# A change to a kernel

A Trainium2 kernel in raw Bass. Each change is traced through the code before it is run; then its result is given, and at the end why.

## The inputs

From the reference program:

~~~python
D_MODEL = 2048
BATCH = 1
SEQ = 256
DEPTH = 2
CTX_LEN = 256
GRID_W = 64
N_EVEN = (DEPTH + 1) // 2
N_ODD = DEPTH // 2
ADA_CHUNKS = 6
NORM_EPS = 1e-6
A_WIDTH = D_MODEL // 2
A_HEAD_DIM = 64
A_HEADS = A_WIDTH // (2 * A_HEAD_DIM)
ROPE_BASE = 10000.0
Q_BLOCK = 128
B_WIDTH = D_MODEL - A_WIDTH
B_HEAD_DIM = 64
B_HEADS = B_WIDTH // B_HEAD_DIM
DECAY_LORA = 64
ICLR_LORA = 64
GATE_LORA = 160
GN_EPS = 64e-5
B_COLS = 3 * B_WIDTH + 2 * DECAY_LORA + 2 * ICLR_LORA + GATE_LORA
IN_COLS = 3 * A_WIDTH + B_COLS
CONV_WIDTH = 31
CONV_CH = D_MODEL
D_FF = 4 * D_MODEL
kernel_name = 'hybrid_diffattn_rwkv7_conformer_dit'
~~~

The reference program's inputs, by name, type and shape:

~~~text
x: float32 [1, 256, 2048]
c: float32 [1, 2048]
ctx: float32 [1, 256, 2048]
c_ctx: float32 [2048]
ada_w: float32 [2, 2048, 12288]
ada_b: float32 [2, 12288]
norm1_g: float32 [2, 2048]
norm2_g: float32 [2, 2048]
mlp_w1: float32 [2, 2048, 8192]
mlp_w2: float32 [2, 8192, 2048]
mix_in_w: float32 [1, 2048, 6560]
mix_out_w: float32 [1, 2048, 2048]
q_norm_g: float32 [1, 64]
k_norm_g: float32 [1, 64]
lambda_q1: float32 [1, 64]
lambda_k1: float32 [1, 64]
lambda_q2: float32 [1, 64]
lambda_k2: float32 [1, 64]
subln_g: float32 [1, 128]
shift_mu: float32 [1, 3488]
decay_w0: float32 [1, 2, 1024]
decay_up: float32 [1, 2, 64, 1024]
iclr_a0: float32 [1, 2, 1024]
iclr_up: float32 [1, 2, 64, 1024]
gate_up: float32 [1, 160, 1024]
k_k: float32 [1, 1024]
k_a: float32 [1, 1024]
r_k: float32 [1, 16, 64]
gn_w: float32 [1, 1024]
gn_b: float32 [1, 1024]
conv_pw1_w: float32 [1, 2048, 4096]
conv_pw1_b: float32 [1, 4096]
conv_dw_w: float32 [1, 31, 2048]
conv_dw_b: float32 [1, 2048]
conv_ln_g: float32 [1, 2048]
conv_ln_b: float32 [1, 2048]
conv_pw2_w: float32 [1, 2048, 2048]
conv_pw2_b: float32 [1, 2048]
~~~

## The kernel

This version passes the check below. Parts that the changes do not touch are left out, as marked.

~~~python
from contextlib import ExitStack
import itertools
import numpy as np
import concourse.bass as bass
from concourse import mybir
ALU = mybir.AluOpType
ACT = mybir.ActivationFunctionType
F32 = mybir.dt.float32
F32R = mybir.dt.float32r
AX_X = mybir.AxisListType.X
P = 128
D = 2048
KT = D // P
SEQ = 256
TOK = 512
D_FF = 4 * D
NB = 512
CHUNK = 4
NCH = KT // CHUNK
AW = 1024
HEADS = 8
HD = 64
GRID_W = 64
IN_COLS = 6560
B0 = 3 * AW
B_COLS = IN_COLS - B0
WL0, AL0, GL0 = 3 * AW, 3 * AW + 128, 3 * AW + 256
GATE = 160
TAPS = 31
# ... lines 30 to 34 left out
LEVELS = 6
HB = P // 2
def shape_constants():
# ... lines 38 to 58 left out
    rows = SEQ // GRID_W
# ... lines 60 to 75 left out
        self.eng, self.sem, self.base, self.n = eng, sem, 0, 0
    def inc(self, ins):
        ins.then_inc(self.sem, 1)
        self.n += 1
# ... lines 80 to 92 left out
P0 = dict(n1g0=0, n1g1=16, n2g0=32, n2g1=48, dwb=64, lng=80, lnb=96)
P0_ROWS = 112
P1 = dict(pw1b=0, mu=32, a0=60, kk=76, ka=84, rk=92, gnw=100, gnb=108)
P1_ROWS = 116
# ... lines 97 to 104 stand in the diff
ADA_L, L_BUF = 16, 3
Q_AT = ADA_A
Q_ALL = Q_AT + ADA_T * HEADS
SCAN = [[0, 1, 2, 3], [1, 0, 3, 2]]
RW_DVE = 36
class Pass:
# ... lines 111 to 114 left out
    def ds(self, n, first=0):
        return bass.ds(self.reg * n + (self.off * n + first), n)
# ... lines 117 to 123 left out
        def sb(name, *shape, dt=F32):
            t[name] = s.enter_context(nc.sbuf_tensor("rw_" + name, list(shape), dt))
# ... lines 126 to 176 left out
        def sb(name, *shape, dt=F32):
            t[name] = s.enter_context(nc.sbuf_tensor("at_" + name, list(shape), dt))
# ... lines 179 to 190 left out
def build_trunk(nc, a, out):
    with ExitStack() as top:
        def sb(stack, name, shape, dt=F32):
            return stack.enter_context(nc.sbuf_tensor(name, shape, dt))
        def sem(name):
            return top.enter_context(nc.semaphore(name))
# ... lines 197 to 199 left out
        ps = top.enter_context(nc.psum_tensor("ps", [P, 8, NB], F32))
# ... lines 201 to 204 left out
        gate = sb(top, "gate", [P, D])
        tmpa = sb(top, "tmpa", [P, 2, NB])
        line = sb(top, "line", [P, 4, NB])
# ... lines 208 to 211 left out
        ident = sb(top, "ident_t", [P, P])
        ones = sb(top, "ones_t", [P, P])
        sel = sb(top, "sel_t", [P, 32])
# ... lines 215 to 219 left out
        dwc = sb(top, "dwc", [P, KT, TAPS])
        small = sb(top, "small", [P, 32])
        cvec = sb(top, "cvec", [P, 4, KT])
        epsc = sb(top, "epsc", [P, 2])
# ... lines 224 to 226 left out
        dwr = gate[0:TAPS, :]
        with ExitStack() as s:
            x4 = sb(s, "x4", [P, 4, D])
            xn4 = sb(s, "xn4", [P, 4, D])
        with ExitStack() as s:
# ... lines 232 to 235 left out
                mx_lo = sb(t, "mx_lo", [P, KT, TOK], F32R)
            with ExitStack() as t:
# ... lines 238 to 244 stand in the diff
            with ExitStack() as t:
                hT_hi = sb(t, "hT_hi", [P, KT, SEQ], F32R)
                hT_lo = sb(t, "hT_lo", [P, KT, SEQ], F32R)
                late = sb(t, "late", [P, NB])
            lpiece = [line[:, 2, :], line[:, 3, :], late[:, :]]
            lacc, lrow = line[:, 0:2, :], rdiag[:, 0, :]
# ... lines 251 to 256 stand in the diff
        table = lambda n: hbuf[:, 1, 2 * NB + n * P:2 * NB + (n + 1) * P].rearrange("p (t d) -> p t d", d=HD)
        cos_k, sin_k, cos_q, sin_q = table(0), table(1), table(2), table(3)
# ... lines 259 to 266 left out
        pe_chunk = sem("pe_chunk")
# ... lines 268 to 275 left out
        MIX_STEPS = ADA_M * KT
        macc_ok, mrow_ps, mrow_ok, mrow_st = sem("macc_ok"), sem("mrow_ps"), sem("mrow_ok"), sem("mrow_st")
# ... lines 278 to 287 stand in the diff
        mix_st = [sem(f"mix_st{b}") for b in range(4)]
        dve_s, act_s = sem("dve_steps"), sem("act_steps")
# ... lines 290 to 296 left out
        def weight_src(mat, col, n=NB, row=0):
            return mat[bass.ds(row, D), bass.ds(col, n)].rearrange("(k p) n -> p k n", p=P)
        def send(sp, src, n, before, between=None):
            for c in range(NCH):
# ... lines 301 to 307 left out
                sp.dma_start(raw[:, c, :, 0:n], src[:, c * CHUNK:(c + 1) * CHUNK, :]).then_inc(raw_in[c], 16)
# ... lines 309 to 320 left out
        def pe_ada_columns(pe, q):
            pe.wait_ge(ada_part, q + 1)
            if q >= 2 and q % 2 == 0:
                pe.wait_ge(cols_ok, q // 2)
# ... lines 325 to 328 left out
        def act_ada(act, layer, col, q, slot, stored, acc):
            act.wait_ge(pe_ada, q * 4 + 4)
            act.wait_ge(ada_st, stored)
            nc.scalar.activation(part[:, slot, :], ps[:, ADA_ACC[acc], :], ACT.Copy).then_inc(ada_part, 1)
            act.wait_ge(ada_part, q + 1)
            act.dma_start(mod_d[layer, :, bass.ds(col, NB)], part[0:P:32, slot, :]).then_inc(ada_st, 16)
        def act_split(act, m, b, n=NB, behind=None, chunks=range(NCH)):
            for c in chunks:
                act.wait_ge(raw_in[c], b * 16 + 16)
                if not (isinstance(m, int) and m == 0):
                    act.wait_ge(pe_chunk, m * 4 + (c - 3))
                nc.scalar.activation(split_hi[:, c, :, 0:n], raw[:, c, :, 0:n], ACT.Copy).then_inc(hi_done, 1)
                if behind:
                    behind(c)
# ... lines 343 to 349 left out
        def pe_product(pe, m, groups, before_chunk=None, bank_free=None):
            for c in range(NCH):
# ... lines 352 to 355 left out
                for g, (stationary, wc, x_hi, x_lo, dst, opens) in enumerate(groups):
                    if c == 0 and bank_free:
                        bank_free(g)
                    for kk in range(CHUNK):
                        k = c * CHUNK + kk
                        first, last = k == 0, k == KT - 1
# ... lines 362 to 366 left out
                        for i, (l, r) in enumerate(seq):
                            mm = pe.matmul(dst, l, r, start=(first and i == 0 and opens), stop=(last and i == 2),
                                           skip_group_check=True)
                mm.then_inc(pe_chunk, 1)
        def pe_joined(pe, m, base, before_chunk=None, bank_free=None):
            for c in range(NCH):
# ... lines 373 to 376 left out
                for j in range(4):
                    if c == 0 and j == 0:
                        bank_free()
                    for kk in range(CHUNK):
                        k = c * CHUNK + kk
                        both = xa[:, k, :, :].rearrange("p a t -> p (a t)")
                        pe.matmul(ps[:, base + j, :], split_hi[:, c, kk, j * P:(j + 1) * P], both, start=(k == 0), stop=False,
                                  skip_group_check=True)
# ... lines 385 to 387 left out
        def pe_transposes(pe, n0, src, tiles):
            per = NB // (tiles * P)
            for i in range(KT // per):
# ... lines 391 to 393 left out
                for j in range(per):
                    for t in range(tiles):
                        k = i * per + j
                        o = (j * tiles + t) * P
                        tr = pe.transpose(ps[:, n % 4, o:o + P], src[:, t, k * P:(k + 1) * P], ident[:, :])
                tr.then_inc(tr_ps, 1)
        def pe_first_turns(pe, k0, k1):
            for k in range(k0, k1):
                if k >= 4:
                    pe.wait_ge(xt_ok, k - 3)
                for t in range(4):
                    tr = pe.transpose(ps[:, k % 4, t * P:(t + 1) * P], xn4[:, t, k * P:(k + 1) * P], ident[:, :])
# ... lines 406 to 466 left out
        def act_deviation(act, steps, q):
            squares_at[q] = steps.base + steps.n
            act.wait_ge(norm_sum, q)
            nc.scalar.activation(small[:, 4:6], small[:, 0:2], ACT.Sqrt, scale=1.0 / D, bias=epsc[:, 0:1]).then_inc(norm_std, 1)
# ... lines 471 to 478 left out
        def dve_modulate(dve, n0, tiles, cols, hi, lo):
            per = NB // (tiles * P)
            nb = KT // per
            def low(i):
                n = n0 + i
                dve.wait_ge(tr_hi, n + 1)
                nc.vector.tensor_tensor(lo(i), tmpa[:, n % 2, :].rearrange("p (a t) -> p a t", a=per), hi(i),
                                        ALU.subtract).then_inc(tr_lo, 1)
# ... lines 487 to 500 left out
        def act_high(act, n0, tiles, hi):
            per = NB // (tiles * P)
            for i in range(KT // per):
                n = n0 + i
                act.wait_ge(tr_ts, n + 1)
                nc.scalar.activation(hi(i), tmpa[:, n % 2, :].rearrange("p (a t) -> p a t", a=per), ACT.Copy).then_inc(tr_hi, 1)
        def act_stats(act, q, x, xn, tiles):
# ... lines 508 to 511 left out
            nc.scalar.activation(small[:, 4:4 + tiles], small[:, 0:tiles], ACT.Sqrt, scale=1.0 / D,
                                 bias=epsc[:, 0:1]).then_inc(norm_std, 1)
# ... lines 514 to 516 left out
            for t in range(tiles):
                ins = nc.vector.tensor_scalar(xn[:, t, :], x[:, t, :], small[:, 8 + t:9 + t], None, ALU.mult)
            ins.then_inc(norm_xn, 1)
# ... lines 520 to 526 stand in the diff
            for o in range(2):
                for g in range(parts_of(layer, chunk + o)):
                    r0, col = 32 * g + 16 * o, (chunk + o) * D
                    pool.dma_start(mrow[r0:r0 + 16, m, :], rows_of(mod_d[layer, g, col:col + D])).then_inc(rows_in, 16)
        GATES = [(0, 2), (0, 5), (1, 2), (1, 5)]
        GATE_END = [sum(16 + 16 * parts_of(*x) for x in GATES[:n + 1]) for n in range(4)] + [0]
        def gate_bias(pool, l, c):
            pool.dma_start(gate[:, :], a["ada_b"][l:l + 1, c * D:(c + 1) * D].to_broadcast([P, D])).then_inc(gate_in, 16)
        def gate_part(pool, n, l, c, g):
# ... lines 536 to 538 left out
            pool.dma_start(gate[:, :], mod_d[l, g:g + 1, c * D:(c + 1) * D].to_broadcast([P, D]), accum_op=ALU.add).then_inc(gate_in, 16)
# ... lines 540 to 544 left out
        def mix_out(m):
# ... lines 546 to 550 left out
            for j in range(4):
                r0 = (m - 6) * NB + j * P
                rows = min(P, B_COLS - r0)
# ... lines 554 to 596 left out
        def piece_step(dve, n):
            b, k = divmod(n, KT)
            acc, scale = macc[b % 3], s32[:, k, 0:1]
# ... lines 600 to 660 left out
        def turn_rows(dve, steps, n):
            rows = turned_rows(n)
# ... lines 663 to 706 left out
        def col_of(name, i=0, n=1):
            if name in P0:
                return pcol[:, 0, P0[name] + i:P0[name] + i + n]
            return pcol[:, 1, P1[name] + i:P1[name] + i + n]
# ... lines 711 to 723 left out
        TRB = [3, 6, 0, 1, 3]
# ... lines 725 to 740 left out
        def rwkv_pool(pool, first):
            R = rw["rkv"]
# ... lines 743 to 783 left out
        def act_constant_loads(act):
            for n in ("tri", "blk", "smask", "lmask"):
                t = rw[n]
                dst = t[:, :] if n == "blk" else (t[:, :, :, :] if n == "lmask" else t[:, :, :])
                src = a[n]
                if n == "smask" or n == "tri":
                    src = src.rearrange("p (d n) -> p d n", d=2)
                if n == "lmask":
                    src = src.rearrange("p (l d n) -> p l d n", l=LEVELS, d=2)
                act.dma_start(dst, src).then_inc(rws["cst"], 16)
        def rwkv_act(act, steps, attention):
            W = rws
            four = lambda b: ps[:, b, :].rearrange("p (t s) -> p t s", t=4)
            def rates(x):
                act.wait_ge(W["k"], x.n(1, 1))
                nc.scalar.activation(rw["t12"][:, 0, :], rw["k"][:, :], ACT.Square, scale=rw["cur"][:, C_KK:C_KK + 1]).then_inc(W["sq"], 1)
                for d in range(2):
                    act.wait_ge(W["a_ps"], x.n(2, d + 3))
                    nc.scalar.activation(rw["a"][:, d, :], ps[:, prep_bank(x, d), :], ACT.Sigmoid,
                                         bias=rw["cur"][:, C_A0 + d:C_A0 + d + 1]).then_inc(W["a"], 1)
# ... lines 804 to 1242 left out
        def rwkv_pe(pe, attention):
            W = rws
            R = rw
# ... lines 1246 to 1272 left out
            def turn(x, n):
# ... lines 1274 to 1279 left out
                d, src = (n - 1) // 2, R["kh"] if n % 2 else R["bh"]
                for t in range(4):
                    tile = R["v"][:, t * P:(t + 1) * P] if n == 0 else src[:, d, t, :]
                    tr = pe.transpose(ps[:, TRB[n], t * P:(t + 1) * P], tile, ident[:, :])
# ... lines 1284 to 1333 left out
            def turn_last(x, b):
                pe.wait_ge(W["off_a"], x.n(6, 2))
                pe.wait_ge(W["mb"], x.n(NT_DVE, NT_DVE - 1 + b))
                for j in range(8):
                    for e in range(2):
                        h = own_half(e)
                        mm = pe.matmul(ps[h, MB[b], j * HB:(j + 1) * HB], R["mb"][h, b, j, :], ident[h, h], start=(j == 0), stop=True,
                                       skip_group_check=True)
# ... lines 1342 to 1363 left out
            def corner(x, b):
                pe.wait_ge(W["off_a"], x.n(6, 3 + b))
                pe.wait_ge(W["off_d"], x.n(6, 3 + 2 * b))
                for h in range(2):
                    for c in range(2):
                        for d in range(2):
                            q = own_half(d)
                            o = (2 * h + c) * HB
                            mm = pe.matmul(ps[q, GB[b], o:o + HB], R["zt"][q, b, 2 * h + c, :], R["gz"][q, b, 2 * h + c, :], start=False, stop=True,
                                           skip_group_check=True)
# ... lines 1374 to 1524 left out
        M_PW1 = M_MLP0 + 32
        M_PW2 = M_PW1 + 8
        M_MLP1 = M_PW2 + 4
        B_OFF = Q_ALL
        Q4 = D_FF // D
        ysp_hi, ysp_lo, rest_in = sem("ysp_hi"), sem("ysp_lo"), sem("rest_in")
        res_ps, res_add = sem("res_ps"), sem("res_add")
        act_ps = sem("act_ps")
        sum_ok, half_ok = sem("sum_ok"), sem("half_ok")
# ... lines 1534 to 1543 stand in the diff
        def token_groups(u, hi, lo, base=None):
            b = 2 * u if base is None else base
            return [(False, (0, NB), lambda k, t=t: hi[:, k, t * P:(t + 1) * P], lambda k, t=t: lo[:, k, t * P:(t + 1) * P],
# ... lines 1547 to 1558 left out
        def load_late(pool, n):
# ... lines 1560 to 1562 left out
            pool.dma_start(lpiece[n % L_BUF], ada_src(1, 2 * D + b * NB)[:, k, :]).then_inc(late_in[n % L_BUF], 16)
        def late_step(dve, n):
            b, k = divmod(n, KT)
            acc, scale = lacc[:, b % 2, :], cvec[:, 3, k:k + 1]
            dve.wait_ge(late_in[n % L_BUF], 16 * (n // L_BUF + 1))
            if k == 0:
                if b >= 2:
                    dve.wait_ge(mrow_ps, ADA_M + b - 1)
                nc.vector.tensor_scalar(acc, lpiece[n % L_BUF], scale, None, ALU.mult).then_inc(macc_ok, 1)
# ... lines 1572 to 1588 left out
        def late_rows(act, m, b):
# ... lines 1590 to 1592 left out
            nc.scalar.activation(lrow, ps[:, L_BANK[m % 8], 0:P], ACT.Copy).then_inc(mrow_ok, 1)
            act.wait_ge(mrow_ok, ADA_M + b + 1)
            store_rows(act, 1, 2 * D + b * NB, lrow).then_inc(mrow_st, 16)
        def sync_rest(sp):
            src = lambda m: ("product", m - 1)
# ... lines 1598 to 1606 left out
            for n in range(8):
                send(sp, weight_src(w["pw1"], n // 2 * NB + n % 2 * D), NB, src(M_PW1 + n))
            for n in range(4):
                send(sp, weight_src(w["pw2"], n * NB), NB, src(M_PW2 + n))
# ... lines 1611 to 1615 left out
        def pool_rest(pool):
# ... lines 1617 to 1619 left out
            pool.wait_ge(ysp_hi, 4)
            pool.wait_ge(ysp_lo, 4)
            pool.dma_start(hbuf[:, :, :], a["x"][0].rearrange("(t p) d -> p t d", p=P)).then_inc(rest_in, 16)
            pool.wait_ge(mrow_zero, 1)
            load_mod_rows(pool, 0, 0, 3)
            load_mod_rows(pool, 1, 1, 0)
# ... lines 1626 to 1636 stand in the diff
                if n == 4:
                    for b in range(L_BUF, ADA_L * KT):
                        load_late(pool, b)
                if n == 20:
                    for k in range(4):
                        pool.dma_start(line[0:1, k, :], a["conv_pw2_b"][:, k * NB:(k + 1) * NB]).then_inc(rest_in, 16)
                    pool.wait_ge(tr_ps, TR1 + 8)
                    for o in range(2):
                        pool.dma_start(rdiag[16 * o:16 * o + 16, 0, :], rows_of(mod_d[1, 0, (3 + o) * D:(4 + o) * D])).then_inc(rows_in, 16)
        def act_rest(act, steps):
            stage_end(act, 3)
            def rows_high(c):
                if c < 4:
                    nc.scalar.activation(xa_hi[:, 4 * c:4 * c + 4, :], yT[:, 4 * c:4 * c + 4, :], ACT.Copy).then_inc(ysp_hi, 1)
            rows_high(0)
            act_split(act, M_OUT, M_OUT + B_OFF, NB, lambda c: rows_high(c + 1))
# ... lines 1653 to 1661 left out
            def mlp_quarter(i, m0, abase, rbase, last, squares=False):
                for k in range(8):
                    m = i * 8 + (m0 + k)
                    if not (last and k == 7):
                        act_split(act, m + 1, m + (1 + B_OFF), NB,
# ... lines 1667 to 1670 left out
                    if k < 4:
                        act.wait_ge(pe_chunk, m * 4 + 4)
# ... lines 1673 to 1676 left out
                        nc.scalar.activation(quad(tmpa[:, :, :]), ps[:, UP[k]:UP[k] + 4, SEQ:NB], ACT.Copy).then_inc(half_ok, 1)
                        act.wait_ge(sq_ok, i * 4 + (abase + k + 1))
                        nc.scalar.activation(hT_hi[:, 4 * k:4 * k + 4, :], quad(tmpa[:, :, :]), ACT.Copy).then_inc(hact_hi, 1)
            norm(1, TR0, M_MLP0)
# ... lines 1681 to 1689 stand in the diff
                for j in range(4):
                    src = ps[:, 4 + 2 * (n % 2) + j // 2, (j % 2) * SEQ:(j % 2 + 1) * SEQ]
                    bias = col_of("pw1b", (n % 2) * KT + 4 * b + j)
                    if n % 2 == 0:
                        ins = nc.scalar.activation(quad(tmpa[:, :, :])[:, j, :], src, ACT.Identity, bias=bias)
# ... lines 1695 to 1719 stand in the diff
                    act_squares(act, steps, n - 1, 20 + n)
            norm(3, TR2, M_MLP1)
            for i in range(Q4):
                mlp_quarter(i, M_MLP1, 16, 24, i == Q4 - 1)
        def dve_rest(dve, steps):
# ... lines 1725 to 1731 stand in the diff
                for n, (name, o) in ((2, ("n2g0", 0)), (3, ("n1g1", 32))):
                    steps.inc(V.scalar_tensor_tensor(out=gcol[:, n, :], in0=mcol[:, o + 16:o + 32], scalar=1.0,
# ... lines 1734 to 1740 stand in the diff
            for c in range(4):
                dve.wait_ge(ysp_hi, c + 1)
                V.tensor_tensor(xa_lo[:, 4 * c:4 * c + 4, :], yT[:, 4 * c:4 * c + 4, :], xa_hi[:, 4 * c:4 * c + 4, :],
                                ALU.subtract).then_inc(ysp_lo, 1)
                dve_split_chunk(dve, M_OUT, c)
            def residual(m, k, bank=None):
                dve.wait_ge(pe_chunk, m * 4 + 4)
                cols = slice(k * NB, (k + 1) * NB)
                gb = gate[:, cols].rearrange("p (o n) -> p o n", o=1).to_broadcast([P, 2, NB])
                b = 2 * (k % 2) if bank is None else bank
                V.tensor_tensor(tmpa[:, :, :], ps[:, b:b + 2, :], gb, ALU.mult).then_inc(res_ps, 1)
            def add(k, count):
                cols = slice(k * NB, (k + 1) * NB)
                dve.wait_ge(res_ps, count)
                V.tensor_tensor(hbuf[:, :, cols], hbuf[:, :, cols], tmpa[:, :, :], ALU.add).then_inc(res_add, 1)
                dve.wait_ge(res_add, count)
# ... lines 1757 to 1766 left out
            def mlp_quarter(i, m0, abase, rbase, last):
                for k in range(8):
# ... lines 1769 to 1774 left out
                    if k < 4:
# ... lines 1776 to 1782 left out
                        V.tensor_tensor(hT_lo[:, 4 * k:4 * k + 4, :], quad(tmpa[:, :, :]), hT_hi[:, 4 * k:4 * k + 4, :],
                                        ALU.subtract).then_inc(hact_lo, 1)
# ... lines 1785 to 1806 left out
            steps.inc(V.memset(gpad[:, :, 0:PADW], 0.0))
            steps.link(V.memset(gpad[:, :, PADW + SEQ:], 0.0))
            done = {}
            def tap(f, t):
                x, wt = gpad[:, f, t:t + SEQ], dwc[:, f, t:t + 1]
                if t == 0:
                    ins = V.tensor_scalar(cu[:, f, :], x, wt, col_of("dwb", f), ALU.mult, ALU.add)
                else:
                    dve.wait_ge(steps.sem, done[f])
                    ins = V.scalar_tensor_tensor(out=cu[:, f, :], in0=x, scalar=wt, in1=cu[:, f, :], op0=ALU.mult, op1=ALU.add)
                steps.inc(ins)
                done[f] = steps.base + steps.n
            def convolved():
                steps.wait()
                V.tensor_copy(small[:, 16:17], small[:, 17:18]).then_inc(conv_ok, 1)
            def gate_block(b):
                dve.wait_ge(act_ps, 2 * b + 2)
# ... lines 1824 to 1834 stand in the diff
                    gate_block(n // 2 - 1)
                for c in range(NCH):
                    dve_split_chunk(dve, M_PW1 + n + 1, c)
                    if n >= 2:
# ... lines 1839 to 1854 stand in the diff
            group = lambda p: cu[:, 4 * p:4 * p + 4, :]
            for p in range(6):
                if p < 4:
                    steps.link(V.tensor_tensor(group(p), group(p), bcast(tmpa[:, 0, SEQ:2 * SEQ]), ALU.mult))
                    for f in range(4 * p, 4 * p + 4):
                        ins = V.tensor_scalar(cu[:, f, :], cu[:, f, :], col_of("lng", f), col_of("lnb", f), ALU.mult, ALU.add)
                    ins.then_inc(un_ok, 1)
                if 1 <= p < 5:
                    dve.wait_ge(un_ok, p)
# ... lines 1864 to 1872 stand in the diff
                residual(M_PW2 + n, n)
                add(n, 20 + n + 1)
# ... lines 1875 to 1879 left out
        def pe_rest(pe):
# ... lines 1881 to 1884 left out
            for e in range(4):
                def ready(c, e=e):
                    if e == 0:
                        pe.wait_ge(ysp_hi, c + 1)
                        pe.wait_ge(ysp_lo, c + 1)
# ... lines 1890 to 1903 left out
            def mlp(m0, abase, rbase, tr0):
                for i in range(Q4):
                    for k in range(8):
# ... lines 1907 to 1921 left out
                        def ready(c, i=i, k=k, r=r):
                            if r == 0:
                                normed(tr0, c)
                            elif k == 4:
# ... lines 1926 to 1937 left out
            for n in range(8):
                def free(n=n):
# ... lines 1940 to 1970 stand in the diff
                    if c == 0:
                        if n >= 2:
                            pe.wait_ge(res_ps, 20 + n - 1)
                        else:
                            pe.wait_ge(act_ps, 8)
# ... lines 1976 to 1988 stand in the diff
        @block.sync
        def _(sp):
            sp.dma_start(cvec[:, 0, :], a["c"].rearrange("a (p k) -> p (a k)", k=KT)).then_inc(cv_in, 16)
            sp.dma_start(cvec[:, 1, :], a["c_ctx"].rearrange("(p k) -> p k", k=KT)).then_inc(cv_in, 16)
            sp.dma_start(ident[:, :], a["ident"]).then_inc(cst_in, 16)
            sp.dma_start(sel[:, :], a["sel"]).then_inc(cst_in, 16)
# ... lines 1995 to 1998 left out
            for m in range(MIX_M):
                n = min(NB, IN_COLS - m * NB)
                def pieces(c, m=m):
                    if m == 1 and c == 0:
                        sp.wait_ge(tr_lo, 16)
                        sp.wait_ge(col_ps, ADA_A)
                        sp.wait_ge(pt_ok, 1)
# ... lines 2006 to 2021 left out
        def _(pool):
            pool.wait_ge(init_done, 1)
            rows = [(0, "n1g0", a["norm1_g"][0]), (0, "n1g1", a["norm1_g"][1]), (0, "n2g0", a["norm2_g"][0]),
# ... lines 2025 to 2036 left out
            for src, dst in ((a["cos"], cos_k), (a["sin"], sin_k)):
                pool.dma_start(dst, src.rearrange("p (a n) -> p a n", a=4)[:, 0:2, 0:HD]).then_inc(at_cst, 16)
# ... lines 2039 to 2066 left out
        def _(act):
# ... lines 2068 to 2114 left out
            A = at
# ... lines 2116 to 2124 left out
            def exponentials(i, ns):
                for n in ns:
# ... lines 2127 to 2129 left out
                    nc.scalar.activation(A["e"][:, n, :], ps[:, SC_BANKS[n], :], ACT.Exp, scale=HD ** -0.5,
                                         bias=A["st"][:, 28 + n:29 + n], accum_out=A["st"][:, 32 + n:33 + n]).then_inc(at_e, 1)
# ... lines 2132 to 2141 left out
            def root(i):
# ... lines 2143 to 2145 left out
                nc.scalar.activation(A["st"][:, 46:48], A["st"][:, 40:42], ACT.Sqrt, scale=1.0 / P, bias=epsc[:, 0:1]).then_inc(at_std2, 1)
# ... lines 2147 to 2177 left out
        def _(dve):
            steps = Steps(dve, dve_s)
            steps.inc(nc.vector.memset(s32[:, :, :], 0.0))
            steps.inc(nc.vector.memset(ones[:, :], 1.0))
            steps.inc(nc.vector.memset(epsc[:, 0:1], NORM_EPS))
            steps.inc(nc.vector.memset(epsc[:, 1:2], GN_EPS))
# ... lines 2184 to 2186 left out
            dve.wait_ge(cv_in, 32)
            for i in range(2):
                nc.vector.tensor_tensor(s32[:, :, i], cvec[:, i, :], cvec[:, 2 + i, :], ALU.mult).then_inc(s_ready, 1)
# ... lines 2190 to 2196 stand in the diff
            steps.link(nc.vector.tensor_copy(dwc[:, :, :], ps[:, 7, 0:KT * TAPS].rearrange("p (k t) -> p k t", t=TAPS)))
            nc.vector.tensor_copy(small[:, 31:32], small[:, 30:31]).then_inc(pt_ok, 1)
# ... lines 2199 to 2212 left out
            for m in range(MIX_M):
# ... lines 2214 to 2229 left out
                dve.wait_ge(pe_chunk, 4 * m + 4)
# ... lines 2231 to 2237 left out
            nc.vector.memset(line[:, 0, 0:3 * P], 0.0).then_inc(mrow_zero, 1)
            A = at
# ... lines 2240 to 2311 left out
        def _(pe):
# ... lines 2313 to 2315 left out
            for q in range(ADA_A):
                for c in range(NCH):
                    pe_ada_chunk(pe, q, q, c, q % 2, q - 1 if q >= 2 else None)
                if q == 1:
                    pe.wait_ge(rows_in, 16 * 19)
                    pe.transpose(ps[:, 6, 0:P0_ROWS], prow[0][0:P0_ROWS, :], ident[0:P0_ROWS, 0:P0_ROWS])
                    pe.transpose(ps[:, 6, P0_ROWS:P0_ROWS + P1_ROWS], prow[1][0:P1_ROWS, :], ident[0:P1_ROWS, 0:P1_ROWS])
                    for l in range(2):
                        o = P0_ROWS + P1_ROWS + 96 * l
# ... lines 2325 to 2331 stand in the diff
                    pe_first_turns(pe, *((0, 4), (4, 10), (10, 16))[q - 1])
                if q >= 1:
                    pe_ada_columns(pe, q - 1)
            pe_ada_columns(pe, ADA_A - 1)
            for m in range(MIX_M):
                gs = mix_groups(m)
                banks = [b for b, *_ in mix_out(m)]
                def bank_free(g, m=m, banks=banks):
# ... lines 2340 to 2343 left out
                    elif m == 1:
                        pe.wait_ge(ada_part, ADA_A)
                        pe.wait_ge(tr_ts, 16)
                    elif m > 1:
# ... lines 2348 to 2359 left out
            A = at
            def turned(i):
# ... lines 2362 to 2371 left out
                for t in range(4):
                    tr = pe.transpose(ps[:, 0, t * P:(t + 1) * P], k[:, t, :], ident[:, :])
                tr.then_inc(at_tp, 1)
                for t in range(2):
                    tr = pe.transpose(ps[:, 1, t * P:(t + 1) * P], q[:, t, :], ident[:, :])
                tr.then_inc(at_tp, 1)
# ... lines 2378 to 2387 left out
            def maps_turned(i):
                for t in range(2):
                    pe.wait_ge(at_p, i * 2 + (t + 1))
                    for k in range(4):
                        tr = pe.transpose(ps[:, k // 2, (k % 2) * SEQ + t * P:(k % 2) * SEQ + (t + 1) * P],
# ... lines 2393 to 2405 left out
            def outputs_turned(i):
                pe.wait_ge(at_on, i + 1)
                for t in range(2):
                    tr = pe.transpose(ps[:, 5, SEQ + t * P:SEQ + (t + 1) * P], A["on"][:, t, :], ident[:, :])
# ... lines 2410 to 2455 left out
~~~

## The check

Each version is built for the chip and then run in the instruction-level simulator with its race detector on. The run must end, and the outputs must be finite and agree with the reference within bounds. A version can fail by a data race, a semaphore race, a deadlock, NaN or inf, wrong values, a read of memory that it has not written, or a refusal by the build. The simulator fills memory that was never written with NaN and refuses most reads of bytes that still belong to an earlier tile.

## Change 1, to the kernel above

~~~diff
--- before.py
+++ after.py
@@ -97,8 +97,9 @@
 (C_MR, C_MK, C_MV, C_A0, C_A1, C_KK, C_KA, C_RK, C_GW, C_GB) = range(10)
 C_HR, C_OR, C_OKA = 10, 13, 16
 C_N = 17
-PE_F = 5
-DIAG_SLOTS = 6
+PE_F = 8
+PE_EARLY = 6
+TAP_GROUPS = (TAPS + 3) // 4
 MIX_M = 13
 ADA_A, ADA_T = 8, 1
 ADA_M, M_BUF = 16, 6
@@ -238,7 +239,8 @@
                 under_hi = sb(t, "under_hi", [P, KT, TOK])
                 xT = sb(t, "xT", [P, KT, TOK])
             with ExitStack() as t:
-                diag = sb(t, "diag", [P, DIAG_SLOTS, PE_F, P])
+                wtap_late = sb(t, "wtap_late", [P, PE_F - PE_EARLY, 4 * SEQ])
+                quarters = sb(t, "quarters", [P, 2, 4, SEQ])
             xa = sb(s, "xa", [P, KT, 2, SEQ], F32R)
             xa_hi, xa_lo = xa[:, :, 0, :], xa[:, :, 1, :]
             rdiag = sb(s, "rdiag", [P, 2, P])
@@ -251,6 +253,11 @@
             with ExitStack() as t:
                 gpad = sb(t, "gpad", [P, KT, SEQ + 2 * PADW])
                 cu = sb(t, "cu", [P, KT, SEQ])
+            flat_of = lambda x: x.rearrange("p f t -> p (f t)")
+            wtap_at = ([flat_of(cu[:, KT - PE_F:KT - PE_F + 4, :]), flat_of(cu[:, KT - 4:KT, :]), gate[:, 0:4 * SEQ], gate[:, 4 * SEQ:8 * SEQ],
+                        line[:, 0:2, :].rearrange("p b n -> p (b n)"), line[:, 2:4, :].rearrange("p b n -> p (b n)")]
+                       + [wtap_late[:, n, :] for n in range(PE_F - PE_EARLY)])
+            wtap = [x[:, 0:TAPS * 32].rearrange("p (t c) -> p t c", c=32) for x in wtap_at]
         rw, at = rwkv_memory(nc)
         stage = hbuf[:, 0, :].rearrange("p (b n) -> p b n", n=NB)
         turn = hbuf[:, 1, 0:2 * NB].rearrange("p (s n) -> p s n", n=NB)
@@ -278,10 +285,11 @@
         COLS = P0_ROWS + P1_ROWS + 2 * 96
         cst_in, cv_in, rows_in, x_in = sem("cst_in"), sem("cv_in"), sem("rows_in"), sem("x_in")
         init_done, sig_done, s_ready = sem("init_done"), sem("sig_done"), sem("s_ready")
-        pt_ps, pt_ok = sem("pt_ps"), sem("pt_ok")
+        pt_ok = sem("pt_ok")
         xt_ok = sem("xt_ok")
         ADA_ORDER = [0, 4, 1, 5, 2, 6, 3, 7]
-        mt_ps, cols_ok = sem("mt_ps"), sem("cols_ok")
+        turned_ps, cols_ok = sem("turned_ps"), sem("cols_ok")
+        PARAMETERS, MOD_ROWS, LAST_ROWS = 1, 2, 3
         norm_std, norm_xn, tr_ps, tr_ts, tr_hi, tr_lo = (sem(n) for n in ("norm_std", "norm_xn", "tr_ps", "tr_ts", "tr_hi", "tr_lo"))
         norm_sq, norm_sum = sem("norm_sq"), sem("norm_sum")
         mix_ev_a, mix_ev_d = sem("mix_ev_a"), sem("mix_ev_d")
@@ -520,7 +528,7 @@
         def mod_columns(pe, n):
             for m in range(n):
                 mm = pe.matmul(ps[:, 6, 32 * m:32 * m + 32], mrow[:, m, :], sel[:, :], start=True, stop=True)
-            mm.then_inc(mt_ps, 1)
+            mm.then_inc(turned_ps, 1)
         def parts_of(layer, chunk):
             return 4 if (layer, chunk) in PARTED else 1
         def load_mod_rows(pool, m, layer, chunk):
@@ -1534,10 +1542,12 @@
         sq_ok, hact_hi, hact_lo = sem("sq_ok"), sem("hact_hi"), sem("hact_lo")
         UP = [4, 0, 4, 0]
         DOWN = [4, 6, 0, 2]
-        glu_ok, conv_ok, mean_ps, cen_ok, csq_ok, var_ps2, cstd_ok = (sem(n) for n in (
-            "glu_ok", "conv_ok", "mean_ps", "cen_ok", "csq_ok", "var_ps2", "cstd_ok"))
-        un_ok, sgm_ok, sil_ok, un_hi, un_lo = (sem(n) for n in ("un_ok", "sgm_ok", "sil_ok", "un_hi", "un_lo"))
-        diag_a, diag_used = sem("diag_a"), sem("diag_used")
+        glu_ok, conv_ok, ln_ps, ln_ev, cen_ok, csq_ok, cstd_ok = (sem(n) for n in (
+            "glu_ok", "conv_ok", "ln_ps", "ln_ev", "cen_ok", "csq_ok", "cstd_ok"))
+        un_ok, sgm_ok, sil_ok = (sem(n) for n in ("un_ok", "sgm_ok", "sil_ok"))
+        YSP = 4
+        tap_w, tap_ps, tap_ev, tap_sum, tap_out = (sem(n) for n in ("tap_w", "tap_ps", "tap_ev", "tap_sum", "tap_out"))
+        MEAN_PART, MEAN, VAR_PART, VAR = 1, 2, 3, 4
         MROW_LOADS = sum(parts_of(l, c + o) for l, c in ((0, 3), (1, 0)) for o in range(2))
         TR0, TR1, TR2 = 16, 24, 32
         quad = lambda x: x.rearrange("p a (b t) -> p (a b) t", t=SEQ)
@@ -1626,11 +1636,12 @@
             for j, (n, (l, c)) in enumerate(((4, (0, 5)), (20, (1, 2)), (24, (1, 5)))):
                 pool.wait_ge(res_add, n)
                 if n == 4:
-                    pool.wait_ge(mt_ps, 1)
+                    pool.wait_ge(turned_ps, MOD_ROWS)
                     for b in range(L_BUF):
                         load_late(pool, b)
                 if n == 20:
                     pool.wait_ge(mrow_st, 16 * (ADA_M + ADA_L))
+                    pool.wait_ge(tap_ps, PE_EARLY)
                 gate_bias(pool, l, c)
                 for g in range(parts_of(l, c)):
                     gate_part(pool, j + 1, l, c, g)
@@ -1681,9 +1692,15 @@
             for i in range(Q4):
                 mlp_quarter(i, M_MLP0, 0, 4, False, True)
             norm(2, TR1, M_PW1)
+            def tap_weights(f, taps):
+                for t in taps:
+                    ins = nc.scalar.activation(wtap[f][:, t, :], sel[:, :], ACT.Copy, scale=dwc[:, KT - PE_F + f, t:t + 1])
+                    if t == TAPS - 1:
+                        ins.then_inc(tap_w, 1)
             for n in range(8):
                 m, b = M_PW1 + n, n // 2
-                act_split(act, m + 1, m + 1 + B_OFF)
+                act_split(act, m + 1, m + 1 + B_OFF, NB,
+                          (lambda c, f=n - 1: tap_weights(f, range(8 * c, min(8 * c + 8, TAPS)))) if 1 <= n <= PE_EARLY else None)
                 act.wait_ge(pe_chunk, 4 * m + 4)
                 if n % 2 == 0 and b:
                     act.wait_ge(glu_ok, b)
@@ -1695,25 +1712,40 @@
                     else:
                         ins = nc.scalar.activation(gpad[:, 4 * b + j, PADW:PADW + SEQ], src, ACT.Sigmoid, bias=bias)
                 ins.then_inc(act_ps, 1)
-            act.wait_ge(pe_chunk, 4 * (M_PW1 + 8))
-            for t in range(TAPS):
-                if t >= DIAG_SLOTS:
-                    act.wait_ge(diag_used, t - DIAG_SLOTS + 1)
-                for j in range(PE_F):
-                    ins = nc.scalar.activation(diag[:, t % DIAG_SLOTS, j, :], ident[:, :], ACT.Copy, scale=dwc[:, KT - PE_F + j, t:t + 1])
-                ins.then_inc(diag_a, 1)
+            def tap_quarters(f):
+                act.wait_ge(tap_ps, f + 1)
+                if f >= 2:
+                    act.wait_ge(tap_sum, f - 1)
+                h = f % 2 * SEQ
+                nc.scalar.activation(quarters[:, f % 2, :, :], ps[:, 0:4, h:h + SEQ], ACT.Copy).then_inc(tap_ev, 1)
+            def tap_output(f):
+                act.wait_ge(tap_sum, f + 1)
+                nc.scalar.activation(cu[:, KT - PE_F + f, :], ps[:, 4, f % 2 * SEQ:(f % 2 + 1) * SEQ], ACT.Identity,
+                                     bias=col_of("dwb", KT - PE_F + f)).then_inc(tap_out, 1)
+            late_taps = [(f, t) for f in range(PE_EARLY, PE_F) for t in range(TAPS)]
+            for f in range(PE_F):
+                tap_quarters(f)
+                for g, t in late_taps[11 * f:11 * f + 11]:
+                    tap_weights(g, [t])
+                if f:
+                    tap_output(f - 1)
+            tap_output(PE_F - 1)
+            act.wait_ge(ln_ps, MEAN_PART)
+            nc.scalar.activation(tmpa[:, 1, 0:SEQ], ps[:, 6, 0:SEQ], ACT.Copy, scale=1.0 / 32).then_inc(ln_ev, 1)
             for p in range(4):
                 act.wait_ge(cen_ok, p + 1)
                 nc.scalar.activation(gpad[:, 4 * p:4 * p + 4, 0:SEQ], cu[:, 4 * p:4 * p + 4, :], ACT.Square).then_inc(csq_ok, 1)
-            act.wait_ge(var_ps2, 1)
-            nc.scalar.activation(tmpa[:, 0, 0:SEQ], ps[:, 7, 0:SEQ], ACT.Sqrt, scale=1.0 / D, bias=epsc[:, 0:1]).then_inc(cstd_ok, 1)
+            act.wait_ge(ln_ps, VAR_PART)
+            nc.scalar.activation(tmpa[:, 1, SEQ:2 * SEQ], ps[:, 7, 0:SEQ], ACT.Copy, scale=1.0 / 32).then_inc(ln_ev, 1)
+            act.wait_ge(ln_ps, VAR)
+            nc.scalar.activation(tmpa[:, 0, 0:SEQ], ps[:, 7, SEQ:2 * SEQ], ACT.Sqrt, scale=1.0 / D, bias=epsc[:, 0:1]).then_inc(cstd_ok, 1)
             for p in range(5):
                 if p < 4:
                     act.wait_ge(un_ok, p + 1)
                     nc.scalar.activation(gpad[:, 4 * p:4 * p + 4, 0:SEQ], cu[:, 4 * p:4 * p + 4, :], ACT.Sigmoid).then_inc(sgm_ok, 1)
                 if p:
                     act.wait_ge(sil_ok, p)
-                    nc.scalar.activation(xa_hi[:, 4 * p - 4:4 * p, :], cu[:, 4 * p - 4:4 * p, :], ACT.Copy).then_inc(un_hi, 1)
+                    nc.scalar.activation(xa_hi[:, 4 * p - 4:4 * p, :], cu[:, 4 * p - 4:4 * p, :], ACT.Copy).then_inc(ysp_hi, 1)
             for n in range(4):
                 act_split(act, M_PW2 + n + 1, M_PW2 + n + 1 + B_OFF, chunks=HELD if n == 3 else range(NCH))
                 if n:
@@ -1725,7 +1757,7 @@
             V = nc.vector
             stage_end(dve, 3)
             def modulation_columns():
-                dve.wait_ge(mt_ps, 1)
+                dve.wait_ge(turned_ps, MOD_ROWS)
                 for m, (l, o) in enumerate(((0, 48), (1, 0))):
                     steps.inc(V.tensor_tensor(mcol[:, 32 * m:32 * m + 32], ps[:, 6, 32 * m:32 * m + 32], bcol[:, l, o:o + 32], ALU.add))
                 steps.wait()
@@ -1734,7 +1766,7 @@
                                                      in1=col_of(name, 0, KT), op0=ALU.add, op1=ALU.mult))
                 steps.wait()
             def last_modulation_columns():
-                dve.wait_ge(mt_ps, 2)
+                dve.wait_ge(turned_ps, LAST_ROWS)
                 steps.link(V.tensor_tensor(mcol[:, 64:96], ps[:, 6, 0:32], bcol[:, 1, 48:80], ALU.add))
                 steps.link(V.scalar_tensor_tensor(out=gcol[:, 4, :], in0=mcol[:, 80:96], scalar=1.0,
                                                   in1=col_of("n2g1", 0, KT), op0=ALU.add, op1=ALU.mult))
@@ -1824,11 +1856,11 @@
                 g = gpad[:, 4 * b:4 * b + 4, PADW:PADW + SEQ]
                 V.tensor_tensor(g, g, quad(tmpa[:, :, :]), ALU.mult).then_inc(glu_ok, 1)
                 dve.wait_ge(glu_ok, b + 1)
-            order = iter([(f, t) for fs in (range(0, 4), range(4, 8), range(8, KT - PE_F)) for t in range(TAPS) for f in fs])
+            order = iter([(f, t) for fs in (range(0, 4), range(4, KT - PE_F)) for t in range(TAPS) for f in fs])
             def taps(count):
                 for f, t in itertools.islice(order, count):
                     tap(f, t)
-                    if t == TAPS - 1 and f in (3, 7, KT - PE_F - 1):
+                    if t == TAPS - 1 and f in (3, KT - PE_F - 1):
                         convolved()
             for n in range(8):
                 if n >= 2 and n % 2 == 0:
@@ -1839,16 +1871,11 @@
                         taps(7)
             gate_block(3)
             taps(TAPS * KT)
-            dve.wait_ge(diag_used, TAPS)
-            for j in range(PE_F):
-                f = KT - PE_F + j
-                steps.inc(V.tensor_scalar(cu[:, f, :], ps[:, j // 2, (j % 2) * SEQ:(j % 2 + 1) * SEQ], col_of("dwb", f), None, ALU.add))
-            convolved()
             bcast = lambda x: x.rearrange("p (o t) -> p o t", o=1).to_broadcast([P, 4, SEQ])
-            dve.wait_ge(mean_ps, 1)
+            dve.wait_ge(ln_ps, MEAN)
             for p in range(4):
                 c4 = cu[:, 4 * p:4 * p + 4, :]
-                V.scalar_tensor_tensor(out=c4, in0=bcast(ps[:, 6, 0:SEQ]), scalar=-1.0 / D, in1=c4, op0=ALU.mult, op1=ALU.add).then_inc(cen_ok, 1)
+                V.scalar_tensor_tensor(out=c4, in0=bcast(ps[:, 6, SEQ:2 * SEQ]), scalar=-1.0 / D, in1=c4, op0=ALU.mult, op1=ALU.add).then_inc(cen_ok, 1)
             dve.wait_ge(cstd_ok, 1)
             steps.link(V.reciprocal(tmpa[:, 0, SEQ:2 * SEQ], tmpa[:, 0, 0:SEQ]))
             dve.wait_ge(cen_ok, 4)
@@ -1864,9 +1891,9 @@
                     dve.wait_ge(sgm_ok, p)
                     V.tensor_tensor(group(p - 1), group(p - 1), gpad[:, 4 * p - 4:4 * p, 0:SEQ], ALU.mult).then_inc(sil_ok, 1)
                 if p >= 2:
-                    dve.wait_ge(un_hi, p - 1)
+                    dve.wait_ge(ysp_hi, YSP + p - 1)
                     V.tensor_tensor(xa_lo[:, 4 * p - 8:4 * p - 4, :], group(p - 2), xa_hi[:, 4 * p - 8:4 * p - 4, :],
-                                    ALU.subtract).then_inc(un_lo, 1)
+                                    ALU.subtract).then_inc(ysp_lo, 1)
             dve.wait_ge(gate_in, GATE_END[2])
             for n in range(4):
                 dve_split(dve, M_PW2 + n + 1, HELD if n == 3 else range(NCH))
@@ -1940,31 +1967,59 @@
                     if n >= 2:
                         pe.wait_ge(act_ps, n - 1)
                 pe_product(pe, M_PW1 + n, feature_groups(2 + n % 2, xa_hi, xa_lo), (lambda c: normed(TR1, c)) if n == 0 else None, two(free))
-            pe.wait_ge(glu_ok, 4)
-            pe.wait_ge(act_ps, 8)
-            def mean_of(fs, count):
-                pe.wait_ge(conv_ok, count)
-                for f in fs:
-                    mm = pe.matmul(ps[:, 6, 0:SEQ], ones[:, :], cu[:, f, :], start=(f == 0), stop=(f == KT - 1))
+            def tapped(f):
+                pe.wait_ge(tap_w, f + 1)
+                pe.wait_ge(glu_ok, (KT - PE_F + f) // 4 + 1)
+                if f >= 2:
+                    pe.wait_ge(tap_ev, f - 1)
+                h = f % 2 * SEQ
+                for i in range(TAP_GROUPS):
+                    for r in range(4):
+                        rows = slice(32 * r, 32 * r + 32)
+                        for c in range(4):
+                            t = 4 * i + (c - r) % 4
+                            if t < TAPS:
+                                mm = pe.matmul(ps[32 * c:32 * c + 32, r, h:h + SEQ], wtap[f][rows, t, :], gpad[rows, KT - PE_F + f, t:t + SEQ],
+                                               start=(i == 0), stop=(t + 4 >= TAPS), skip_group_check=True)
+                mm.then_inc(tap_ps, 1)
+            def quarters_summed(f):
+                pe.wait_ge(tap_ev, f + 1)
+                if f == 0:
+                    pe.wait_ge(act_ps, 8)
+                if f >= 2:
+                    pe.wait_ge(tap_out, f - 1)
+                for r in range(4):
+                    mm = pe.matmul(ps[32 * r:32 * r + 32, 4, f % 2 * SEQ:(f % 2 + 1) * SEQ], sel[:, :], quarters[:, f % 2, r, :], start=True, stop=True,
+                                   skip_group_check=True)
+                mm.then_inc(tap_sum, 1)
+            def column_sums(bank, src, b, first, last):
+                for g in range(4):
+                    mm = pe.matmul(ps[32 * g:32 * g + 32, bank, 0:SEQ], ones[:, 0:32], src(4 * b + g), start=first, stop=last, skip_group_check=True)
                 return mm
-            for t in range(TAPS):
-                pe.wait_ge(diag_a, t + 1)
-                for j in range(PE_F):
-                    mm = pe.matmul(ps[:, j // 2, (j % 2) * SEQ:(j % 2 + 1) * SEQ], diag[:, t % DIAG_SLOTS, j, :], gpad[:, KT - PE_F + j, t:t + SEQ],
-                                   start=(t == 0 and j % 2 == 0), stop=(t == TAPS - 1), skip_group_check=True)
-                mm.then_inc(diag_used, 1)
-                if t == 1:
-                    mean_of(range(0, 4), 1)
-                if t == 24:
-                    mean_of(range(4, 8), 2)
-            mean_of(range(8, KT - PE_F), 3)
-            mm = mean_of(range(KT - PE_F, KT), 4)
-            mm.then_inc(mean_ps, 1)
+            channels = lambda f: cu[:, f, :]
+            for f in range(PE_F):
+                tapped(f)
+                if f:
+                    quarters_summed(f - 1)
+                if f == 1:
+                    pe.wait_ge(conv_ok, 1)
+                    column_sums(6, channels, 0, True, False)
+                if f == 6:
+                    pe.wait_ge(tap_out, 4)
+                    column_sums(6, channels, 2, False, False)
+            quarters_summed(PE_F - 1)
+            pe.wait_ge(conv_ok, 2)
+            column_sums(6, channels, 1, False, False)
+            pe.wait_ge(tap_out, PE_F)
+            column_sums(6, channels, 3, False, True).then_inc(ln_ps, 1)
+            pe.wait_ge(ln_ev, 1)
+            pe.matmul(ps[:, 6, SEQ:2 * SEQ], ones[:, :], tmpa[:, 1, 0:SEQ], start=True, stop=True, skip_group_check=True).then_inc(ln_ps, 1)
             for b in range(4):
                 pe.wait_ge(csq_ok, b + 1)
-                for f in range(4 * b, 4 * b + 4):
-                    mm = pe.matmul(ps[:, 7, 0:SEQ], ones[:, :], gpad[:, f, 0:SEQ], start=(f == 0), stop=(f == KT - 1))
-            mm.then_inc(var_ps2, 1)
+                mm = column_sums(7, lambda f: gpad[:, f, 0:SEQ], b, b == 0, b == 3)
+            mm.then_inc(ln_ps, 1)
+            pe.wait_ge(ln_ev, 2)
+            pe.matmul(ps[:, 7, SEQ:2 * SEQ], ones[:, :], tmpa[:, 1, SEQ:2 * SEQ], start=True, stop=True, skip_group_check=True).then_inc(ln_ps, 1)
             pe.wait_ge(rest_in, 16 + 64)
             for n in range(4):
                 def ready(c, n=n):
@@ -1976,13 +2031,13 @@
                         for t in range(2):
                             pe.matmul(ps[:, 2 * (n % 2) + t, :], ones[0:1, 0:P], line[0:1, n, :], start=True, stop=False, skip_group_check=True)
                     if n == 0:
-                        pe.wait_ge(un_hi, c + 1)
-                        pe.wait_ge(un_lo, c + 1)
+                        pe.wait_ge(ysp_hi, YSP + c + 1)
+                        pe.wait_ge(ysp_lo, YSP + c + 1)
                 groups = [g[:5] + (False,) for g in token_groups(n % 2, xa_hi, xa_lo)]
                 pe_product(pe, M_PW2 + n, groups, ready)
                 if n == 1:
                     pe.wait_ge(rows_in, 16 * 19 + 16 * (MROW_LOADS + 2))
-                    pe.matmul(ps[:, 6, 0:32], rdiag[0:32, 0, :], sel[0:32, :], start=True, stop=True).then_inc(mt_ps, 1)
+                    pe.matmul(ps[:, 6, 0:32], rdiag[0:32, 0, :], sel[0:32, :], start=True, stop=True).then_inc(turned_ps, 1)
             norm(3, TR2)
             mlp(M_MLP1, 16, 24, TR2)
         block = top.enter_context(nc.Block())
@@ -2190,7 +2245,7 @@
             dve.wait_ge(s_ready, 2)
             steps.inc(nc.vector.tensor_tensor(cvec[:, 3, :], cvec[:, 0, :], cvec[:, 2, :], ALU.mult))
             dve_scale(dve, 0, steps, x4, xn4, 4)
-            dve.wait_ge(pt_ps, 1)
+            dve.wait_ge(turned_ps, PARAMETERS)
             steps.inc(nc.vector.tensor_copy(pcol[:, 0, 0:P0_ROWS], ps[:, 6, 0:P0_ROWS]))
             steps.inc(nc.vector.tensor_copy(pcol[:, 1, 0:P1_ROWS], ps[:, 6, P0_ROWS:P0_ROWS + P1_ROWS]))
             steps.inc(nc.vector.tensor_copy(bcol[:, :, :], ps[:, 6, P0_ROWS + P1_ROWS:COLS].rearrange("p (l c) -> p l c", l=2)))
@@ -2325,7 +2380,7 @@
                         pe.transpose(ps[:, 6, o:o + 96], brow[l][0:96, :], ident[0:96, 0:96])
                     for k in range(KT):
                         tr = pe.transpose(ps[:, 7, k * TAPS:(k + 1) * TAPS], dwr[:, k * P:(k + 1) * P], ident[0:TAPS, 0:TAPS])
-                    tr.then_inc(pt_ps, 1)
+                    tr.then_inc(turned_ps, 1)
                     pe.wait_ge(pt_ok, 1)
                 if q in (1, 2, 3):
                     pe.wait_ge(norm_xn, 1)
~~~

### Trace

1. The hunks, in order.
- Constants: `PE_F` 5→8, `PE_EARLY = 6`, `TAP_GROUPS = 34 // 4 = 8`; `DIAG_SLOTS` goes.
- `diag` becomes `wtap_late` and `quarters`.
- `wtap` views over `cu`, `gate`, `line` and `wtap_late`.
- `pt_ps` and `mt_ps` merge into `turned_ps`; `mod_columns` follows.
- New semaphores `tap_*`, `ln_ps`, `ln_ev`; `un_hi`/`un_lo` become `ysp_hi`/`ysp_lo` past `YSP = 4`.
- Pool: waits `turned_ps` 2, and `tap_ps` 6 before the gate load at n = 20.
- ACT: tap weights in the PW1 loop, then quarters, outputs, mean and variance copies.
- DVE: convolves features 0..7 only; mean is read from bank 6, upper half.
- PE: `tapped` (banks 0..3), `quarters_summed` (bank 4), `column_sums` (banks 6, 7).
- PW2 waits, last modulation columns and the parameter wait are renamed.

2. `turned_ps`: PE raises it after the parameter transposes (1), after `mod_columns` (2), and at PW2 n = 1 (3). Waiters use 1, 2 and 3 respectively. One engine raises it, in program order, so no later event can meet an earlier wait. `ysp_hi` gets four from `rows_high` and four from the LN split; `YSP + c + 1` runs 5..8, and DVE's `YSP + p - 1` for p = 2..5 is also 5..8. Closed.

3. Who owns the `wtap` bytes? Each view needs 31·32 = 992 floats of 1024. `wtap[0]` and `wtap[1]` are `cu` 8..11 and 12..15. DVE's order now covers `range(0, 4)` and `range(4, 8)`, so it never writes there during the taps. ACT's `tap_output(0)` writes `cu` 8 after `tap_sum` 1, issued by PE after `tapped(0)` and `tapped(1)`. `tap_output(4)` writes `cu` 12 after `tapped(1)`. No live weight is overwritten.

4. `gate` and `line`: ACT writes them for f = 2..5 at PW1 n = 3..6. The previous gate is read by residuals before norm(2), and PW1 products wait on that norm. Pool reloads `gate` and `line` after `pool.wait_ge(tap_ps, PE_EARLY)`, when `tapped(0..5)` has finished. DVE asks for `GATE_END[2]` only at PW2, so this added wait forms no cycle. The lines placing the last late steps are left out; the printed pool wait on `mrow_st` does not contradict it.

5. `wtap_late` and `quarters` take 8192 + 8192 = 16384 bytes against 15360 for `diag`, and their stack closes before the 32768-byte `xa`, which reuses the bytes. Does removing `act.wait_ge(pe_chunk, 4 * (M_PW1 + 8))` expose PW1's input? Both are first written after `act.wait_ge(tap_ps, f + 1)` with f = 0, which PE raises behind all eight PW1 products. The later `xa_hi` writes follow the complete LN chain, hence all their readers. Closed.

6. Weights count: `tap_w` is raised at t = 30 only. Early features give 6. `late_taps` has 62 entries, 11 per trip: feature 6 ends at index 30 (trip 2), feature 7 at index 61 (trip 5). PE's `tapped(6)` needs 7 and `tapped(7)` needs 8; ACT's trips 2 and 5 need only `tap_ps` 3 and 6. At f = 6 PE waits `tap_out` 4, which ACT raises in trip 4. No deadlock.

7. Arithmetic: for i = 0, r = 1, c = 0, t = 3; for i = 7 the t = 31 member is skipped. Each bank r and quadrant c receives one start at i = 0, then accumulates. The Trainium skill's PSUM page confines a start's clearing to bank × quadrant, so quadrants do not clear each other, and row tiles use separate banks. The other half's bits are cleared but its data stays. `sel`, which sums rows p, p+32, and so on in `mod_columns`, makes block diagonals and then sums the four residues into `32 * r`. The sums are right.

8. Mean: `column_sums` puts features f mod 4 = g in quadrant g, ACT scales by 1/32, and `ones` sums 32 equal rows per quadrant. This yields the full total. The order b = 0, 2, 1, 3 starts only at b = 0. The handshakes are `ln_ps` 1..4 and `ln_ev` 1..2. `cu` 8..15 reaches DVE through `tap_out` 8 and `ln_ps` 2. Closed.

9. Padding and glu: `tapped(0)` needs `glu_ok` (8+0)//4+1 = 3, and f = 4 needs 4. These match blocks 2 and 3. Bank 4 and bank 6 first writes follow `act_ps` 8 in `quarters_summed(0)`. Closed.

10. Can ACT read a bank while PE writes it? `tapped(0)` writes banks 0..3, columns 0..255, and raises `tap_ps` to 1. ACT then executes `ps[:, 0:4, h:h + SEQ]` with h = 0, on all four quadrants. PE goes straight to `tapped(1)`: its waits are `tap_w` 2 and `glu_ok` 3; `if f >= 2` skips the `tap_ev` wait. It writes columns 256..511 of the same banks 0..3, all quadrants. At f = 2 PE needs `tap_ev` 1, which protects quarter 0 only, while ACT's quarter 1 read may run beside it. At f = 7 the wait is `tap_ev` 6, covering quarter 5 and leaving quarter 6's read free to run beside `tapped(7)`.

11. Are disjoint columns enough? Byte ranges never overlap, so a byte-level race is absent. The Trainium skill's PSUM page says two engines on one bank × 32-partition quadrant collide even at disjoint columns, and the chip does not arbitrate. Only whole-bank or quadrant separation helps, and neither is present.

12. Bank 4 repeats it: `quarters_summed(f)` waits `tap_out` f − 1, so at f = 2 it needs output 0 while ACT may still be reading output 1's half. For f = 1 there is no `tap_out` wait at all. PE writes one half while ACT's `tap_output(0)` reads the other. Printed PW1 code, in contrast, alternates whole banks 4–5 and 6–7.

13. Weighing: counts, aliases and arithmetic hold. The unordered PE writes and ACT reads in banks 0..3 come first, at `tapped(1)` against `tap_quarters(0)`, with both released by the same event and 124 matmuls following at once. The forecast is a PSUM bank conflict; the remaining doubt is whether halves of a bank are judged by bank or by byte.

Verdict before the run: it fails with a data race (chance of passing: 36 in 100).

### Result

The version failed with a data race.

~~~text
PsumBankConflict: PSUM bank conflict (core 0): Activation READ(ps) and the earlier PE WRITE(ps) both use PSUM bank 0, partitions 0-31, and nothing orders them: the earlier instruction is PE instruction #12467 and engine Activation is only synchronized with PE instructions through #12450.
Prior Instruction I-25737 :  PE Matmult out=[dt.float32@ps_set+256:[[4096, 32], [1, 256]]] in=[dt.float32@gpad_set+2578:[[4576, 32], [1, 256]], dt.float32@cu_set+3200:[[4096, 32], [1, 32]]] start_tensor_calc=False stop_tensor_calc=False tile_size=(32, 32) tile_position=(0, 0) 
Current Instruction I-5016 : ACT Activation wait:S[tap_ps]>=1 out=[dt.float32@quarters_set:[[2048, 128], [1, 1024]]] in=[dt.float32@ps_set:[[4096, 128], [512, 4], [1, 256]], 0, 1, 0] func=ActivationFunctionType.Copy  update:S[tap_ev]++1
~~~

## Trying a fix

Step 10 found it: matmul #12467 is `tapped(1)` at `ps`+256, 17 past #12450, beyond `tap_ps` 1 which releases ACT. Step 12 found bank 4's twin. Banks 0..3 need `tap_ev` f, as PW1 holds 4..7; the sums can alternate banks 4 and 5.

~~~diff
--- before.py
+++ after.py
@@ -1721,5 +1721,5 @@
             def tap_output(f):
                 act.wait_ge(tap_sum, f + 1)
-                nc.scalar.activation(cu[:, KT - PE_F + f, :], ps[:, 4, f % 2 * SEQ:(f % 2 + 1) * SEQ], ACT.Identity,
+                nc.scalar.activation(cu[:, KT - PE_F + f, :], ps[:, 4 + f % 2, 0:SEQ], ACT.Identity,
                                      bias=col_of("dwb", KT - PE_F + f)).then_inc(tap_out, 1)
             late_taps = [(f, t) for f in range(PE_EARLY, PE_F) for t in range(TAPS)]
@@ -1971,6 +1971,6 @@
                 pe.wait_ge(tap_w, f + 1)
                 pe.wait_ge(glu_ok, (KT - PE_F + f) // 4 + 1)
-                if f >= 2:
-                    pe.wait_ge(tap_ev, f - 1)
+                if f:
+                    pe.wait_ge(tap_ev, f)
                 h = f % 2 * SEQ
                 for i in range(TAP_GROUPS):
@@ -1990,5 +1990,5 @@
                     pe.wait_ge(tap_out, f - 1)
                 for r in range(4):
-                    mm = pe.matmul(ps[32 * r:32 * r + 32, 4, f % 2 * SEQ:(f % 2 + 1) * SEQ], sel[:, :], quarters[:, f % 2, r, :], start=True, stop=True,
+                    mm = pe.matmul(ps[32 * r:32 * r + 32, 4 + f % 2, 0:SEQ], sel[:, :], quarters[:, f % 2, r, :], start=True, stop=True,
                                    skip_group_check=True)
                 mm.then_inc(tap_sum, 1)
~~~

Each `tapped(f)` now follows ACT's read of feature f - 1. That read needs only `tap_ps` f and, from f = 3, `tap_sum` f - 2, both raised earlier on PE, so no cycle forms. Bank 5 is free after `act_ps` 8, and `tap_out` f - 1 protects each reused sum bank. No memory is added. A fault hidden behind the first, in left-out late steps or aliases, is the main doubt. Chance of passing: 84 in 100.

The patched version passed the check.

The pass fits a cure: waits now order the users of banks 0..3, and the sums alternate banks 4 and 5. The run tested neither part of the patch alone and was not on a chip. The patch gives up the overlap of ACT's quarter copy with the next feature's tap matmuls, so the halves `h` serve nothing. The reason "as PW1 holds 4..7" holds only until `act_ps` 8; after that the feature sums take banks 4 and 5 and the column sums take bank 6, so a second set of four tap banks is still not free.

## Why change 1 failed

The rule is that unordered accesses by two engines to one bank × 32-partition quadrant conflict, whatever the columns; the Trainium skill's PSUM page states it. Before the change, DVE read the tap sums only after `dve.wait_ge(diag_used, TAPS)`, behind the last tap matmul.

A chip would be harmed whenever the accesses overlap: that page gives `PSUM_COLLISION`, status 1004 and mostly wrong read data.

The trace in hindsight. The forecast was right. Step 10 decided it, naming the very pair, and step 11 supplied the bank rule. Step 13 is false in "both released by the same event": only ACT waits for `tap_ps` 1; PE enters `tapped(1)` in program order once `tap_w` 2 and `glu_ok` 3 are met, as step 10 says. Step 11's "Only whole-bank or quadrant separation helps" is too narrow: a semaphore wait also helps, and the patched version uses one for banks 0..3. Step 6's "need only `tap_ps` 3 and 6" is false: `tap_quarters(2)` and `tap_quarters(5)` also wait for `tap_sum` 1 and 4, but PE raises those before it enters `tapped(2)` and `tapped(5)`, so the conclusion of no deadlock stands. Step 4 rested partly on left-out late-row lines, step 7 on the unprinted contents of `sel`. The result settles step 13's doubt: judged by bank. Step 12's second fault in bank 4 follows from the same rule, but no run showed it; the patched version lacks it, since neighbouring sums alternate between banks 4 and 5 and `tap_out` guards each reuse.

To carry over. When a change double-buffers PSUM between any two of PE, ACT and DVE, check that the two slots lie in different banks or quadrants, or that a wait orders them; two column halves of one bank are not two buffers.
